# A change to a kernel

A Trainium2 kernel in Tile for eight cores. Each change is traced through the code before it is run; then its result is given, and at the end why.

## The reference

~~~python
import math
import jax, jax.numpy as jnp
from jax import lax
import numpy as np
D_MODEL = 1024
BATCH = 1
SEQ = 512
DEPTH = 2
N_MIXERS = 2
N_CONV = (DEPTH + 1) // 2
N_ATTN = DEPTH // 2
CONV_WIDTH = 31
N_HEADS = 16
HEAD_DIM = D_MODEL // N_HEADS
BLOCK_Q = 128
PEER_HEADS = 8
PEER_DQ = 256
PEER_DQH = PEER_DQ // 2
N_KEYS = 128
N_EXPERTS = N_KEYS * N_KEYS
PEER_TOPK = 16
PEER_CHUNK = 128
ADA_CHUNKS = 6
EPS = 1e-6
kernel_name = 'hybrid_conv_stickbreak_peer_adaln'
def _rmsnorm(x, g):
    x32 = x.astype(jnp.float32)
    y = x32 * lax.rsqrt(jnp.mean(x32 * x32, axis=-1, keepdims=True) + EPS)
    return y.astype(x.dtype) * g
def _layernorm(x, g, b):
    x32 = x.astype(jnp.float32)
    mu = jnp.mean(x32, axis=-1, keepdims=True)
    var = jnp.mean(jnp.square(x32 - mu), axis=-1, keepdims=True)
    y = (x32 - mu) * lax.rsqrt(var + EPS)
    return y.astype(x.dtype) * g + b
def _conformer_conv(h, w_in, b_in, w_dw, b_dw, ln_g, ln_b, w_out, b_out):
    a, gate = jnp.split(h @ w_in + b_in, 2, axis=-1)
    u = a * jax.nn.sigmoid(gate)
    u = lax.conv_general_dilated(
        u, w_dw[:, None, :], window_strides=(1,),
        padding=[(CONV_WIDTH - 1, 0)],
        dimension_numbers=('NWC', 'WIO', 'NWC'),
        feature_group_count=D_MODEL) + b_dw
    u = jax.nn.silu(_layernorm(u, ln_g, ln_b))
    return u @ w_out + b_out
def _stick_breaking_attention(h, w_qkv, w_o):
    B, S, _ = h.shape
    qkv = (h @ w_qkv).reshape(B, S, 3, N_HEADS, HEAD_DIM)
    q = jnp.transpose(qkv[:, :, 0], (0, 2, 1, 3))
    k = jnp.transpose(qkv[:, :, 1], (0, 2, 1, 3))
    v = jnp.transpose(qkv[:, :, 2], (0, 2, 1, 3))
    scale = 1.0 / math.sqrt(HEAD_DIM)
    outs = []
    for blk in range(S // BLOCK_Q):
        q0 = blk * BLOCK_Q
        kend = q0 + BLOCK_Q
        qb = q[:, :, q0:kend]
        kb = k[:, :, :kend]
        vb = v[:, :, :kend]
        z = jnp.einsum('bhqd,bhkd->bhqk', qb, kb).astype(jnp.float32) * scale
        t_idx = q0 + jnp.arange(BLOCK_Q)[:, None]
        s_idx = jnp.arange(kend)[None, :]
        mask = s_idx < t_idx
        log_beta = jax.nn.log_sigmoid(z)
        log_1m = jnp.where(mask, -jax.nn.softplus(z), 0.0)
        log_w = log_beta + lax.cumsum(log_1m, axis=3, reverse=True) - log_1m
        a = jnp.where(mask, jnp.exp(log_w), 0.0).astype(vb.dtype)
        outs.append(jnp.einsum('bhqk,bhkd->bhqd', a, vb))
    o = jnp.concatenate(outs, axis=2)
    o = jnp.transpose(o, (0, 2, 1, 3)).reshape(B, S, N_HEADS * HEAD_DIM)
    return o @ w_o
def _peer(h, w_q, sub_keys, u_tab, v_tab):
    B, S, D = h.shape
    T = B * S
    hf = h.reshape(T, D)
    q = (hf @ w_q).reshape(T, PEER_HEADS, 2, PEER_DQH)
    s = jnp.einsum('thcd,hcnd->thcn', q, sub_keys).astype(jnp.float32)
    top_s, top_i = lax.top_k(s, PEER_TOPK)
    cand = (top_s[:, :, 0, :, None] + top_s[:, :, 1, None, :]).reshape(
        T, PEER_HEADS, PEER_TOPK * PEER_TOPK)
    best_s, best_c = lax.top_k(cand, PEER_TOPK)
    i1 = jnp.take_along_axis(top_i[:, :, 0], best_c // PEER_TOPK, axis=-1)
    i2 = jnp.take_along_axis(top_i[:, :, 1], best_c % PEER_TOPK, axis=-1)
    experts = i1 * N_KEYS + i2
    gates = jax.nn.softmax(best_s, axis=-1).astype(h.dtype)
    n_chunk = T // PEER_CHUNK
    hk = PEER_HEADS * PEER_TOPK
    xs = hf.reshape(n_chunk, PEER_CHUNK, D)
    es = experts.reshape(n_chunk, PEER_CHUNK, hk)
    gs = gates.reshape(n_chunk, PEER_CHUNK, hk)
    def chunk(args):
        xc, ec, gc = args
        u_sel = u_tab[ec]
        act = jax.nn.gelu(jnp.einsum('tkd,td->tk', u_sel, xc), approximate=False) * gc
        return jnp.einsum('tk,tkd->td', act, v_tab[ec])
    y = lax.map(chunk, (xs, es, gs))
    return y.reshape(B, S, D)
def setup_float32(seed: int = 0) -> dict:
    key = jax.random.key(0)
    ks = jax.random.split(key, 24)
    D = D_MODEL
    n = jax.random.normal
    f = jnp.float32
    inv = D ** -0.5
    return {
        'x': n(ks[0], (BATCH, SEQ, D), f),
        'c': n(ks[1], (BATCH, D), f),
        'ada_w': n(ks[2], (DEPTH, D, ADA_CHUNKS * D), f) * (0.5 * inv),
        'ada_b': n(ks[3], (DEPTH, ADA_CHUNKS * D), f) * 0.01,
        'norm_mix_g': 1.0 + 0.02 * n(ks[4], (DEPTH, D), f),
        'norm_ffn_g': 1.0 + 0.02 * n(ks[5], (DEPTH, D), f),
        'cv_w_in': n(ks[6], (N_CONV, D, 2 * D), f) * inv,
        'cv_b_in': n(ks[7], (N_CONV, 2 * D), f) * 0.01,
        'cv_w_dw': n(ks[8], (N_CONV, CONV_WIDTH, D), f) * CONV_WIDTH ** -0.5,
        'cv_b_dw': n(ks[9], (N_CONV, D), f) * 0.01,
        'cv_ln_g': 1.0 + 0.02 * n(ks[10], (N_CONV, D), f),
        'cv_ln_b': n(ks[11], (N_CONV, D), f) * 0.01,
        'cv_w_out': n(ks[12], (N_CONV, D, D), f) * inv,
        'cv_b_out': n(ks[13], (N_CONV, D), f) * 0.01,
        'sb_w_qkv': n(ks[14], (N_ATTN, D, 3 * N_HEADS * HEAD_DIM), f) * inv,
        'sb_w_o': n(ks[15], (N_ATTN, N_HEADS * HEAD_DIM, D), f) * (N_HEADS * HEAD_DIM) ** -0.5,
        'pk_w_q': n(ks[16], (DEPTH, D, PEER_HEADS * PEER_DQ), f) * inv,
        'pk_keys': n(ks[17], (DEPTH, PEER_HEADS, 2, N_KEYS, PEER_DQH), f) * PEER_DQH ** -0.5,
        'pk_u': n(ks[18], (DEPTH, N_EXPERTS, D), f) * inv,
        'pk_v': n(ks[19], (DEPTH, N_EXPERTS, D), f),
        'final_g': 1.0 + 0.02 * n(ks[20], (D,), f),
    }
def reference_float32(x, c, ada_w, ada_b, norm_mix_g, norm_ffn_g, cv_w_in, cv_b_in, cv_w_dw,
              cv_b_dw, cv_ln_g, cv_ln_b, cv_w_out, cv_b_out, sb_w_qkv, sb_w_o,
              pk_w_q, pk_keys, pk_u, pk_v, final_g):
    c_act = jax.nn.silu(c)
    for i in range(DEPTH):
        mod = (c_act @ ada_w[i] + ada_b[i])[:, None, :]
        sh1, sc1, g1, sh2, sc2, g2 = jnp.split(mod, ADA_CHUNKS, axis=-1)
        h = _rmsnorm(x, norm_mix_g[i]) * (1.0 + sc1) + sh1
        j = i // N_MIXERS
        if i % N_MIXERS == 0:
            m = _conformer_conv(h, cv_w_in[j], cv_b_in[j], cv_w_dw[j], cv_b_dw[j],
                                cv_ln_g[j], cv_ln_b[j], cv_w_out[j], cv_b_out[j])
        else:
            m = _stick_breaking_attention(h, sb_w_qkv[j], sb_w_o[j])
        x = x + g1 * m
        h = _rmsnorm(x, norm_ffn_g[i]) * (1.0 + sc2) + sh2
        x = x + g2 * _peer(h, pk_w_q[i], pk_keys[i], pk_u[i], pk_v[i])
    return _rmsnorm(x, final_g)
_drawn_inputs = setup_float32
def setup_float32(seed=0):
    import zlib
    import numpy as np
    out = dict(_drawn_inputs(seed))
    spreads = {}
    factors = {'norm_mix_g': 2.736,
     'cv_b_in': 4.221,
     'cv_b_dw': 3.205,
     'cv_ln_g': 2.922,
     'cv_ln_b': 4.126,
     'cv_b_out': 3.014,
     'final_g': 2.939}
    for name, (base, spread) in spreads.items():
        noise = np.random.default_rng([zlib.crc32(name.encode()), seed]).standard_normal(out[name].shape)
        drawn = base * np.exp(spread * noise) if base else spread * noise
        out[name] = __import__('jax').numpy.asarray(drawn.astype(out[name].dtype))
    for name, factor in factors.items():
        out[name] = (out[name] * factor).astype(out[name].dtype)
    return out
def setup_inputs():
    return {k: jnp.asarray(v).astype(jnp.bfloat16) for k, v in setup_float32(0).items()}
def reference(**inputs):
    out = reference_float32(**{k: v.astype(jnp.float32) for k, v in inputs.items()})
    return jax.tree.map(lambda v: v.astype(jnp.bfloat16), out)
~~~

## The kernel

This version passes the check below. Parts that the changes do not touch are left out, as marked.

~~~python
from concourse import mybir
import concourse.bass as bass
BF = mybir.dt.bfloat16
F16 = mybir.dt.float16
F32 = mybir.dt.float32
I32 = mybir.dt.int32
ALU = mybir.AluOpType
ACTF = mybir.ActivationFunctionType
AX = mybir.AxisListType
ET = mybir.EngineType
S8 = ("core_a", "core_b", "hbm")
GROUPS = [list(range(8))]
EPS = 1e-6
NEG = -3.0e38
SYNC = mybir.DependencyInfo(mybir.DependencyClass.Sync, mybir.DependencyReason.DATA)
def input_shard_spec():
    return {
        "c": (None, S8),
        "ada_w": (None, S8, None),
        "cv_w_dw": (None, None, S8),
        "cv_b_dw": (None, S8),
        "pk_w_q": (None, None, S8),
        "pk_keys": (None, S8, None, None, None),
        "pk_u": (None, S8, None),
        "pk_v": (None, S8, None),
    }
def kernel(tc, ins, outs):
    nc = tc.nc
    out = outs[0]
    V, A, P, T, SP = nc.vector, nc.scalar, nc.gpsimd, nc.tensor, nc.sync
# ... lines 31 to 35 left out
    ):
        def psum(dt=F32, n=None):
            return pp.tile([128, n or (512 if dt == F32 else 1024)], dt, name="ps", tag="ps")
        def exchange(dst, src, **kw):
            with tc.collective(replica_groups=GROUPS, shared_outs=[dst], sems=1) as cc:
                inc = cc.remote_dma_broadcast_einops(dst, src, remote_sem=cc.sems[0], **kw)
                cc.wait_inc(cc.sems[0], inc, acquire=[dst], expected_ns=2500)
        def reduce_exchange(dst, src, pattern):
            with tc.collective(replica_groups=GROUPS, shared_ins=[src], shared_outs=[dst], sems=1) as cc:
                inc = cc.remote_dma_broadcast_einops(dst, src, remote_sem=cc.sems[0], reduce=pattern, op=ALU.add)
                cc.wait_inc(cc.sems[0], inc, acquire=[dst], acquire_for_writing=[src], expected_ns=2500)
        def bc(ap, shape, axis):
            return ap.unsqueeze(axis).to_broadcast(shape)
        flight = []
        def load(out_, in_, depth=2):
            i = SP.dma_start(out=out_, in_=in_)
            if len(flight) >= depth:
                tc.add_manual_dep(i.ins, flight[-depth].ins.name, SYNC, reason="bound the loads in flight")
            flight.append(i)
            return i
        vgm = big.tile([16, 128], BF, name="vgm", offset=65536)
        vgf = big.tile([16, 128], BF, name="vgf", offset=65792)
        vr = cp.tile([34, 128], BF, name="vr")
        vw = cp.tile([32, 128], BF, name="vw")
        cT = cp.tile([128, 1], BF, name="cT")
        def rows(ap):
            return ap.rearrange("(r q) -> r q", q=128)
        A.dma_start(out=cT[:], in_=ins["c"][0, :].rearrange("(p o) -> p o", o=1))
        csig = cp.tile([128, 1], F32, name="csig")
        adab = cp.tile([96, 128], BF, name="adab")
# ... lines 66 to 74 left out
        ada = [big.tile([128, 6144], BF, name=f"ada{l}", offset=81920 + 12288 * l) for l in range(2)]
        def load_ada(l, *parts):
            for i in parts:
                load(ada[l][:, 1024 * i:1024 * i + 1024], ins["ada_w"][l, :, 1024 * i:1024 * i + 1024], depth=3)
        xt = [cp.tile([128, 2, 1024], BF, name=f"xt{h}", tag="ob", bufs=2) for h in range(2)]
        win = big.tile([128, 8, 256], BF, name="win", offset=24576)
        winm = big.tile([128, 8, 256], F16, name="winm", offset=61440)
        xs = [big.tile([32, 1024], BF, name=f"xs{h}", offset=28672 + 2048 * h) for h in range(2)]
        def load_x(h):
            for i in range(2):
                load(xt[h][:, i, :], ins["x"][0, 256 * h + 128 * i:256 * h + 128 * i + 128, :], depth=3)
        load_ada(0, 0, 1)
        load_x(0)
        for g in (1, 0):
            for k in (0, 4):
                load(win[:, k:k + 4, 128 * g:128 * g + 128], ins["cv_w_in"][0, 128 * k:128 * k + 512, bass.ds(pid * 128 + 1024 * g, 128)].rearrange("(k p) f -> p k f", p=128), depth=3)
            if g == 1:
                SP.dma_start(out=vr[32:34, :], in_=ins["cv_b_in"][0].rearrange("(g q) -> g q", q=1024)[:, bass.ds(pid * 128, 128)])
                for (r0, v) in ((0, ins["cv_ln_g"][0, :]), (8, ins["cv_ln_b"][0, :]), (16, ins["cv_b_out"][0, :]), (24, ins["final_g"][:])):
                    SP.dma_start(out=vr[r0:r0 + 8, :], in_=rows(v))
        P.memset(winm[:, 0, 0:1], 0.0)
        load_x(1)
        load_ada(0, 2, 3, 4, 5)
        wo, wq, kn, nat, vt, UT = {}, {}, {}, {}, {}, {}
        RA, RB = 0, 32768
        def load_wo(m, src):
            wo[m] = big.tile([128, 8, 1024], BF, name=f"wo{m}", offset=65536)
            for k in range(8):
                load(wo[m][:, k, :], src[128 * k:128 * k + 128, :], depth=2 if m else 3)
        def load_routing(l):
            wq[l] = cp.tile([128, 8, 256], BF, name="wq")
            for k in (0, 4):
                load(wq[l][:, k:k + 4, :], ins["pk_w_q"][l, 128 * k:128 * k + 512, :].rearrange("(k p) f -> p k f", p=128), depth=2 if l else 3)
            kn[l] = cp.tile([128, 2, 128], BF, name="kn")
            SP.dma_start(out=kn[l][:], in_=ins["pk_keys"][l, 0].rearrange("c n d -> n c d"))
        def load_u(l, *tiles):
            for a in tiles:
                nat[l, a] = big.tile([128, 1024], BF, name=f"nat{l}{a}", offset=(RA if l else RB) + 2048 * a)
                load(nat[l, a][:], ins["pk_u"][l, 128 * a:128 * a + 128, :], depth=2 if l else 3)
        def load_v(l):
            for a in range(16):
                vt[l, a] = big.tile([128, 1024], BF, name=f"vt{l}{a}", offset=(RA if l else RB) + 2048 * a)
                load(vt[l, a][:], ins["pk_v"][l, 128 * a:128 * a + 128, :])
# ... lines 118 to 125 left out
        onesf = cp.tile([128, 128], F32, name="onesf")
        P.memset(onesf[:], 1.0)
        id16 = cp.tile([128, 128], F16, name="id16")
        P.affine_select(out=id16[:], in_=onesf[:], pattern=[[-1, 128]], compare_op=ALU.is_equal, fill=0.0, base=0, channel_multiplier=1)
        idb = cp.tile([128, 128], BF, name="idb")
        V.tensor_copy(idb[:], id16[:])
        mean16 = cp.tile([128, 128], F16, name="mean16")
        V.memset(mean16[:], 1.0 / 1024.0)
        meanb = cp.tile([128, 128], BF, name="meanb")
        V.memset(meanb[:], 1.0 / 1024.0)
        epsc = cp.tile([128, 1], F32, name="epsc")
        P.memset(epsc[:], -0.5)
        u = cp.tile([128, 544], F16, name="u")
        V.memset(u[:, 0:32], 0.0)
        ca = cp.tile([128, 1], F16, name="ca")
        va = cp.tile([128, 128], F32, name="va")
        vc = cp.tile([128, 34], F32, name="vc")
        vwc = cp.tile([128, 32], F32, name="vwc")
        gmix = [va[:, 8 * l:8 * l + 8] for l in range(2)]
        gffn = [va[:, 16 + 8 * l:24 + 8 * l] for l in range(2)]
        lng, lnb, bout, fing = vc[:, 0:8], vc[:, 8:16], vc[:, 16:24], vc[:, 24:32]
        bin0, bin1, wdw, bdw = vc[:, 32:33], vc[:, 33:34], vwc[:, 0:31], vwc[:, 31:32]
        SH = [128, 8, 32]
        def flat(ap):
            return ap.rearrange("p a b -> p (a b)")
        def rsqrt(y, v, n):
            t = cp.tile([128, n], F32, name=f"nt{n}", tag=f"nt{n}", bufs=2)
            w = cp.tile([128, n], F32, name=f"nw{n}", tag=f"nw{n}", bufs=2)
            V.tensor_scalar(out=y.bitcast(I32), in0=v.bitcast(I32), scalar1=-0.5, scalar2=1597463007.0, op0=ALU.mult, op1=ALU.add)
            V.tensor_tensor(out=t[:], in0=y, in1=y, op=ALU.mult)
            V.tensor_scalar(out=y, in0=y, scalar1=0.37480021, scalar2=None, op0=ALU.mult)
            V.tensor_tensor(out=t[:], in0=t[:], in1=v, op=ALU.mult)
            V.scalar_tensor_tensor(out=w[:], in0=t[:], scalar=-3.337006270686025, in1=t[:], op0=ALU.add, op1=ALU.mult)
            V.scalar_tensor_tensor(out=y, in0=w[:], scalar=5.005098142192727, in1=y, op0=ALU.add, op1=ALU.mult)
        M = [None, None]
        msums = {}
        def mod_sums(l, j0, j1, i0=None, i1=None):
            i0, i1 = (j0, j1) if i0 is None else (i0, i1)
            pm = psum()
            if (l, j0) not in msums:
                msums[l, j0] = cp.tile([128, 8 * (j1 - j0)], F32, name=f"ms{l}{j0}")
            for b in range(8 * i0, 8 * i1):
                T.matmul(pm[:, b:b + 1], ada[l][:, 128 * b:128 * b + 128], ca[:], start=b == 8 * i0, stop=True, skip_group_check=True)
            (V.tensor_copy if j0 else A.copy)(msums[l, j0][:, 8 * (i0 - j0):8 * (i1 - j0)], pm[:, 8 * i0:8 * i1])
        def mod_send(l, j0, j1):
            mg = cp.tile([128, 8, 8 * (j1 - j0)], F32, name=f"mg{l}{j0}", tag="mg")
            exchange(mg[:], msums[l, j0][:], repeat="R p j -> S p R j")
            msums[l, j0] = mg
        def mod_use(l, j0, j1):
            mg = msums[l, j0]
            if j0 == 0:
                M[l] = cp.tile([128, 6, 8], F32, name=f"m{l}")
            m = M[l][:, j0:j1, :]
            V.tensor_reduce(out=flat(m), in_=mg[:].rearrange("p r j -> p j r"), axis=AX.X, op=ALU.add)
            V.tensor_tensor(out=flat(m), in0=flat(m), in1=va[:, 32 + 48 * l + 8 * j0:32 + 48 * l + 8 * j1], op=ALU.add)
            for (j, g) in ((1, gmix[l]), (4, gffn[l])):
                if j0 <= j < j1:
                    V.scalar_tensor_tensor(out=M[l][:, j, :], in0=M[l][:, j, :], scalar=1.0, in1=g, op0=ALU.add, op1=ALU.mult)
        def mod(l, name):
            return M[l][:, ("b1", "a1", "g1", "b2", "a2", "g2").index(name), :]
        kT = {}
        def transpose_keys(l):
            kT[l] = cp.tile([128, 2, 128], BF, name="kT")
            ps = psum(BF)
            for c in range(2):
                T.transpose(ps[:, 128 * c:128 * c + 128], kn[l][:, c, :], idb[:])
            V.tensor_copy(flat(kT[l][:]), ps[:, 0:256])
        def transpose_u(l, *tiles):
            for a in tiles:
                UT[l, a] = big.tile([128, 1024], BF, name=f"UT{l}{a}", offset=(RB if l else RA) + 2048 * a)
                ps = psum(BF)
                for c in range(8):
                    T.transpose(ps[:, 128 * c:128 * c + 128], nat[l, a][:, 128 * c:128 * c + 128], idb[:])
                eng = V.tensor_copy if a in ((0, 11, 13, 15) if l else (4, 6, 8)) else A.copy
                eng(UT[l, a][:], ps[:])
        def rstd_of(h, sqb, eng=None):
            pv = psum()
            for k in range(8):
                T.matmul(pv[:, 0:32], meanb[:], sqb[:, k, :], start=k == 0, stop=k == 7)
            ve = cp.tile([128, 32], F32, name=f"ve{h}")
            V.tensor_scalar(out=ve[:], in0=pv[:, 0:32], scalar1=EPS, scalar2=None, op0=ALU.add)
            rs = cp.tile([128, 32], F32, name=f"rs{h}")
            if eng is P:
                P.tensor_tensor(out=rs[:], in0=ve[:], in1=epsc[:].to_broadcast([128, 32]), op=ALU.pow)
            else:
                rsqrt(rs[:], ve[:], 32)
            return rs
        xres = [cp.tile(SH, F32, name=f"xres{h}") for h in range(2)]
        sqx = [cp.tile(SH, BF, name=f"sqx{h}") for h in range(2)]
        xa = [cp.tile(SH, F32, name=f"xa{h}") for h in range(2)]
        hall = [None, None]
        def residual(h, pz, g, j0, j1, square=None):
            n = j1 - j0
            d = cp.tile([128, 8, 32], F32, name=f"dres{h}")
            V.tensor_tensor(out=d[:, j0:j1, :], in0=pz[:, 0:32 * n].rearrange("p (a b) -> p a b", b=32), in1=bc(g[:, j0:j1], [128, n, 32], 2), op=ALU.mult)
            V.tensor_tensor(out=xres[h][:, j0:j1, :], in0=xres[h][:, j0:j1, :], in1=d[:, j0:j1, :], op=ALU.add)
            if square is A:
                A.activation(flat(sqx[h][:, j0:j1, :]), flat(xres[h][:, j0:j1, :]), ACTF.Square)
            else:
                V.tensor_tensor(out=sqx[h][:, j0:j1, :], in0=xres[h][:, j0:j1, :], in1=xres[h][:, j0:j1, :], op=ALU.mult)
        def project_residual(h, src, w, g1, square=None):
            pj = psum()
            for j in range(8):
                for k in range(8):
                    T.matmul(pj[:, 32 * j:32 * j + 32], w[:, k, 128 * j:128 * j + 128], src[:, k, :], start=k == 0, stop=k == 7)
            residual(h, pj, g1, 0, 8, square)
        def normed_gather(h, a, b, mid=None, eng=None):
            V.tensor_tensor(out=xa[h][:], in0=xres[h][:], in1=bc(a, SH, 2), op=ALU.mult)
            if mid:
                mid()
            r = rstd_of(h, sqx[h], eng)
            V.tensor_tensor(out=xa[h][:], in0=xa[h][:], in1=bc(r[:], SH, 1), op=ALU.mult)
            hm = cp.tile(SH, F16, name=f"hm{h}")
            V.tensor_tensor(out=hm[:], in0=xa[h][:], in1=bc(b, SH, 2), op=ALU.add)
            t = cp.tile([128, 8, 256], F16, name=f"hall{h}")
            exchange(t[:], flat(hm[:]), repeat="R p f -> S p R f")
            v = t[:].rearrange("p r (c t) -> p r c t", t=32)
            hall[h] = lambda c: v[:, :, c, :]
        ssq = cp.tile([128, 4], F32, name="ssq")
        rst = cp.tile([128, 4], F32, name="rst")
        fr = [cp.tile([128, 7, 128], F32, name=f"fr{h}", tag="oa", bufs=2) for h in range(2)]
        bb = cp.tile([128, 2], F32, name="bb")
        b1h = cp.tile([128, 8], F16, name="b1h")
        xT = [big.tile([128, 8, 256], BF, name=f"xT{h}", offset=16384 + 4096 * h) for h in range(2)]
        diag = big.tile([128, 31, 128], BF, name="diag", offset=106496)
        gb = cp.tile([128, 8], F32, name="gb")
        def diagonals(eng, k0, k1):
            for k in range(k0, k1):
                if eng is A:
                    A.mul(diag[:, k, :], idb[:], wdw[:, k:k + 1])
                else:
                    V.tensor_scalar(out=diag[:, k, :], in0=idb[:], scalar1=wdw[:, k:k + 1], scalar2=None, op0=ALU.mult)
        def conv_norm(h, tiles=(0, 1)):
            junk = [cp.tile([128, 1024], F16, name="junk", tag="gs", bufs=2) for _ in range(2)]
            s = ssq[:, 2 * h:2 * h + 2]
            for i in tiles:
                A.activation(junk[i][:], xt[h][:, i, :], ACTF.Square, scale=1.0 / 32.0, accum_out=s[:, i:i + 1])
        def conv_rstd(h):
            s = ssq[:, 2 * h:2 * h + 2]
            P.tensor_scalar(out=s, in0=s, scalar1=EPS, scalar2=None, op0=ALU.add)
            P.tensor_tensor(out=rst[:, 2 * h:2 * h + 2], in0=s, in1=epsc[:].to_broadcast([128, 2]), op=ALU.pow)
        def conv_rows(h):
            ps = psum()
            for i in range(2):
                V.tensor_scalar(out=fr[h][:, i, :], in0=idb[:], scalar1=rst[:, 2 * h + i:2 * h + i + 1], scalar2=None, op0=ALU.mult)
                T.matmul(ps[:, 128 * i:128 * i + 128], onesf[:], fr[h][:, i, :], start=True, stop=True)
            A.copy(fr[h][:, 2:4, :], ps[:, 0:256].rearrange("p (a b) -> p a b", b=128))
        def conv_transpose(h, mid=None):
            for i, eng in ((0, A.copy if h else V.tensor_copy), (1, V.tensor_copy)):
                ps = psum(BF)
                for c in range(8):
                    T.transpose(ps[:, 128 * c:128 * c + 128], xt[h][:, i, 128 * c:128 * c + 128], idb[:])
                eng(xT[h][:, :, 128 * i:128 * i + 128], ps[:].rearrange("p (c t) -> p c t", t=128))
                if i == 0 and mid:
                    mid()
        def conv_weights(g):
            for k in range(8):
                s = slice(128 * g, 128 * g + 128)
                if k % 4 == 3:
                    A.mul(winm[:, k, s], win[:, k, s], mod(0, "a1")[:, k:k + 1])
                else:
                    V.tensor_scalar(out=winm[:, k, s], in0=win[:, k, s], scalar1=mod(0, "a1")[:, k:k + 1], scalar2=None, op0=ALU.mult)
        def conv_bias():
            ps = psum()
            for g in range(2):
                for k in range(8):
                    T.matmul(ps[:, g:g + 1], win[:, k, 128 * g:128 * g + 128], b1h[:, k:k + 1], start=k == 0, stop=k == 7)
            V.tensor_tensor(out=bb[:], in0=ps[:, 0:2], in1=vc[:, 32:34], op=ALU.add)
        pg = {}
        def conv_in(h, g):
            pg[g] = psum()
            for n1, k in enumerate((0, 1, 2, 4, 5, 3, 6, 7)):
                T.matmul(pg[g][:, 0:256], winm[:, k, 128 * g:128 * g + 128], xT[h][:, k, :], start=n1 == 0, stop=n1 == 7)
        def conv_scaled(h, g):
            dst = flat(fr[h][:, 4:6, :]) if g else sg2[h]
            V.tensor_tensor(out=dst, in0=pg[g][:, 0:256], in1=flat(fr[h][:, 2:4, :]), op=ALU.mult)
            if g:
                A.activation(dst, dst, ACTF.Sigmoid, bias=bb[:, 1:2])
            else:
                V.scalar_tensor_tensor(out=u[:, 32 + 256 * h:288 + 256 * h], in0=dst, scalar=bb[:, 0:1], in1=flat(fr[h][:, 4:6, :]), op0=ALU.add, op1=ALU.mult)
        sg2 = [flat(fr[h][:, 0:2, :]) for h in range(2)]
        cvr = {}
        dw = {}
        def conv_dw(h, k0=0, k1=31):
            if k0 == 0:
                dw[h] = psum()
            pc = dw[h]
            for k in range(k0, k1):
                T.matmul(pc[:, 0:256], diag[:, k, :], u[:, 256 * h + 2 + k:256 * h + 258 + k], start=k == 0, stop=k == 30)
            if k1 < 31:
                return
            cvs = cp.tile([128, 256], F16, name=f"cvs{h}")
            A.activation(cvs[:], pc[:, 0:256], ACTF.Identity, bias=bdw)
            cvr[h] = cp.tile(SH, F16, name=f"cvr{h}")
            exchange(cvr[h][:], cvs[:].rearrange("p (s t) -> p s t", t=32), rearrange="R p S f -> S p R f")
        xsT = {}
        def conv_residual_in(h):
            ps = psum(BF)
            xsT[h] = ps
            for k in range(8):
                T.transpose(ps[:, 32 * k:32 * k + 32], xs[h][:, 128 * k:128 * k + 128], idb[0:32, 0:32])
        def conv_residual_add(h):
            ps = xsT[h]
            V.tensor_tensor(out=xres[h][:], in0=ps[:, 0:256].rearrange("p (a b) -> p a b", b=32), in1=bc(gb[:], SH, 2), op=ALU.add)
        xc, yh = {}, {}
        def conv_ln_mean(h):
            pmu = psum()
            for k in range(8):
                T.matmul(pmu[:, 0:32], mean16[:], cvr[h][:, k, :], start=k == 0, stop=k == 7)
            xc[h] = xa[h]
            V.tensor_tensor(out=xc[h][:], in0=cvr[h][:], in1=bc(pmu[:, 0:32], SH, 1), op=ALU.subtract)
            A.activation(flat(sqx[h][:]), flat(xc[h][:]), ACTF.Square)
            V.tensor_tensor(out=xc[h][:], in0=xc[h][:], in1=bc(lng, SH, 2), op=ALU.mult)
        def conv_ln_norm(h, mid=None):
            rs = rstd_of(h, sqx[h])
            if mid:
                mid()
            V.tensor_tensor(out=xc[h][:], in0=xc[h][:], in1=bc(rs[:], SH, 1), op=ALU.mult)
        def conv_ln_act(h, mid=None):
            V.tensor_tensor(out=xc[h][:], in0=xc[h][:], in1=bc(lnb, SH, 2), op=ALU.add)
            if mid:
                mid()
            ysg = cp.tile(SH, F32, name=f"dres{h}")
            A.activation(flat(ysg[:]), flat(xc[h][:]), ACTF.Sigmoid)
            yh[h] = cp.tile(SH, F16, name=f"hm{h}")
            V.tensor_tensor(out=yh[h][:], in0=xc[h][:], in1=ysg[:], op=ALU.mult)
        iota7 = cp.tile([128, 128], I32, name="iota7")
        code = cp.tile([128, 2, 69], I32, name="code")
        iotan = cp.tile([128, 128, 16], F16, name="iotan")
        nones = cp.tile([128, 128], F16, name="nones")
        ntri = cp.tile([128, 128], F16, name="ntri")
        cmask = cp.tile([128, 128], F16, name="cmask")
        nmask = cp.tile([128, 128], F16, name="nmask")
        def late_constants():
            P.iota(code[:, :, 0:32], pattern=[[0, 2], [16, 2], [1, 16]], base=0, channel_multiplier=0)
            P.iota(code[:, :, 32:47], pattern=[[0, 2], [16, 3], [1, 5]], base=32, channel_multiplier=0)
            P.iota(code[:, :, 47:69], pattern=[[0, 2], [16, 11], [1, 2]], base=80, channel_multiplier=0)
            for g in range(4):
                P.iota(iotan[:, 32 * g:32 * g + 32, :], pattern=[[1, 32], [0, 16]], base=32 * g, channel_multiplier=0, allow_small_or_imprecise_dtypes=True)
            P.memset(nones[:], -1.0)
            P.affine_select(out=ntri[:], in_=nones[:], pattern=[[-1, 128]], compare_op=ALU.is_ge, fill=0.0, base=0, channel_multiplier=1)
            P.affine_select(out=cmask[:], in_=onesf[:], pattern=[[1, 128]], compare_op=ALU.is_gt, fill=0.0, base=0, channel_multiplier=-1)
            P.tensor_scalar(out=nmask[:], in0=cmask[:], scalar1=1.0, scalar2=60000.0, op0=ALU.subtract, op1=ALU.mult)
        sk, tops, best, rt, RT, onehot, act, gr, yr = {}, {}, {}, {}, {}, {}, {}, {}, {}
        def scores(l, h, fill):
# ... lines 371 to 374 left out
            qT = cp.tile([128, 2, 256], F16, name=f"qT{h}")
            A.copy(flat(qT[:]), pq[:])
            fill()
            sk[h] = cp.tile([128, 4, 128], F32, name=f"sk{h}")
# ... lines 379 to 385 left out
        def choose(l, h):
            tops = cp.tile([128, 2, 2, 16], F32, name=f"tops{h}")
# ... lines 388 to 394 left out
            cand = cp.tile([128, 2, 69], F32, name=f"cand{h}")
            for (i0, ni, nj, s0) in ((0, 2, 16, 0), (2, 3, 5, 32), (5, 11, 2, 47)):
                shp = [128, 2, ni, nj]
                V.tensor_tensor(
                    out=cand[:, :, s0:s0 + ni * nj].rearrange("p h (i j) -> p h i j", j=nj),
                    in0=bc(tops[:, :, 0, i0:i0 + ni], shp, 3), in1=bc(tops[:, :, 1, 0:nj], shp, 2), op=ALU.add)
            V.scalar_tensor_tensor(out=cand[:].bitcast(I32), in0=cand[:].bitcast(I32), scalar=-256, in1=code[:], op0=ALU.bitwise_and, op1=ALU.bitwise_or)
            best = cp.tile([128, 2, 16], F32, name=f"best{h}")
            ti = cp.tile([128, 2, 2, 16], I32, name=f"ti{h}")
            tif = cp.tile([128, 2, 2, 16], F16, name=f"tif{h}")
# ... lines 405 to 412 left out
            rt[h] = cp.tile([128, 3, 32], F16, name=f"rt{h}")
            df = cp.tile([128, 2, 16], F32, name=f"df{h}")
            V.tensor_tensor(out=df[:], in0=best[:], in1=best[:, :, 0:1].to_broadcast([128, 2, 16]), op=ALU.subtract)
            ex = cp.tile([128, 2, 16], F32, name=f"ex{h}")
            A.activation(flat(ex[:]), flat(df[:]), ACTF.Exp)
            rk = cp.tile([128, 2, 32], I32, name=f"rk{h}")
# ... lines 419 to 421 left out
            rkf = cp.tile([128, 2, 32], F16, name=f"rkf{h}")
            V.tensor_copy(rkf[:], rk[:])
            shp = [128, 2, 16, 16]
            ohr = [cp.tile(shp, F16, name=f"ohr{c}") for c in range(2)]
# ... lines 426 to 429 left out
            zs = cp.tile([128, 2], F32, name=f"zs{h}")
            V.tensor_reduce(out=zs[:], in_=ex[:], axis=AX.X, op=ALU.add)
            for c in range(2):
                with nc.allow_low_precision(reason="sum of one nonzero integer below 128"):
                    V.tensor_reduce(out=rt[h][:, 1 + c, :].rearrange("p (h k) -> p h k", k=16), in_=ohr[c][:].rearrange("p h r k -> p h k r"), axis=AX.X, op=ALU.add)
            rz = cp.tile([128, 2], F32, name=f"rz{h}")
            V.reciprocal(rz[:], zs[:])
            V.tensor_tensor(out=rt[h][:, 0, :].rearrange("p (a b) -> p a b", b=16), in0=ex[:], in1=bc(rz[:], [128, 2, 16], 2), op=ALU.mult)
        def send_choices(l, h):
            pr = psum(F16)
            for v in range(3):
                for i in range(2):
                    T.transpose(pr[0:16, 0:768].rearrange("p (s v t) -> p s v t", v=3, t=32)[:, 4 * i:4 * i + 4, v, :], rt[h][:, v, 16 * i:16 * i + 16], id16[:])
            rs16 = cp.tile([16, 8, 96], F16, name="rs16")
            V.tensor_copy(flat(rs16[:]), pr[0:16, 0:768])
            RT[h] = cp.tile([128, 96], F16, name=f"RT{h}")
            exchange(RT[h][:], rs16[:], rearrange="R k S f -> S (R k) f")
        def onehots(l, h):
            gate, i1v, i2v = RT[h][:, 0:32], RT[h][:, 32:64], RT[h][:, 64:96]
            i1i = cp.tile([128, 2, 32], I32, name="i1i")
            ob = [cp.tile([128, 128, 16], F16, name="ob", tag="ob", bufs=2) for _ in range(2)]
# ... lines 451 to 455 left out
            i1f = cp.tile([128, 2, 32], F16, name="i1f")
            V.tensor_copy(i1f[:], i1i[:])
            ohi = cp.tile([128, 16, 32], F16, name="ohi")
            olo = cp.tile([128, 8, 32], F16, name="olo")
# ... lines 460 to 463 left out
            for p in range(2):
                if p:
                    V.tensor_tensor(out=ob[p][:], in0=iotan[:], in1=bc(i2v[:, 16:32], shp, 1), op=ALU.is_equal)
                oa = cp.tile(shp, F16, name="oa", tag="oa", bufs=2)
# ... lines 468 to 472 left out
        def gates(l, h, p):
            ob, oa = onehot[h, p]
            gs = cp.tile([128, 8, 16, 16], F16, name="gs", tag="gs", bufs=2)
# ... lines 476 to 482 left out
            if p == 0:
                gr[h] = big.tile([128, 2, 8, 16, 16], F16, name=f"gr{l}{h}", offset=98304 + 8192 * h)
            exchange(gr[h][:, p].rearrange("p r i t -> p r (i t)"), gs[:].rearrange("p r i t -> p r (i t)"), rearrange="R p S f -> S p R f")
        def expert_in(l, h, p):
            if p == 0:
                act[h] = big.tile([128, 16, 256], F16, name=f"act{l}{h}", offset=81920 + 8192 * h)
            pu = psum()
            for b in range(2):
                for c in range(8):
                    T.matmul(pu[:, 256 * b:256 * b + 256], UT[l, 2 * p + b][:, 128 * c:128 * c + 128], hall[h](c), start=c == 0, stop=c == 7)
            A.activation(flat(act[h][:, 2 * p:2 * p + 2, :]), pu[:], ACTF.Gelu)
        def weigh(l, h):
            for a in range(0, 16, 2):
                for b in range(2):
                    av = act[h][:, a + b, :].rearrange("p (s q t) -> p s q t", q=2, t=16)
                    V.tensor_tensor(out=av, in0=av, in1=gr[h][:, :, :, a + b, :].rearrange("p q s t -> p s q t"), op=ALU.mult)
        def expert_out(l, h, j, n, last):
            yp = yr[h, "out"] if (h, "out") in yr else None
            if yp is None:
                yp = cp.tile([128, 8, 4, 32], F16, name="yp", tag=f"yp{h}", bufs=1 + h)
# ... lines 503 to 520 left out
            if last:
# ... lines 522 to 524 left out
                if summed:
                    t = cp.tile([128, 32 * m], F16, name=f"yq{h}", tag=f"yq{h}", bufs=2)
                    reduce_exchange(t[:], src, "R p S f -> S p f")
                else:
                    t = cp.tile([128, 8, 32 * m], F16, name=f"yr{h}", tag=f"yr{h}", bufs=2)
# ... lines 530 to 532 left out
        def reduce_out(l, h, j0):
            t, m, summed = yr[h, "in", j0]
            pz = t
            if not summed:
                pz = psum()
                for r in range(8):
                    T.matmul(pz[:, 0:32 * m], id16[:], t[:, r, :], start=r == 0, stop=r == 7)
            residual(h, pz, mod(l, "g2"), j0, j0 + m)
        qk, vv, zt, spt, et = {}, {}, {}, {}, {}
        wqkv = cp.tile([128, 8, 384], BF, name="wqkv")
        attn_off = [98304]
        def attn_tile(cols, name):
            t = big.tile([128, cols], F16, name=name, offset=attn_off[0])
            attn_off[0] += 2 * cols
            return t
        def attn_qkv(h):
# ... lines 549 to 558 left out
            vT = cp.tile([128, 256], F16, name="vT")
# ... lines 560 to 565 left out
        def blocks(h):
            own = [(2 * h, 0, 256, 0), (2 * h + 1, 256, 128, 128)]
            return [own] if h == 0 else [[(0, 0, 256, 0), (1, 256, 256, 0)], own]
# ... lines 569 to 597 left out
        def attn_values(h):
            oT = cp.tile([128, 256], F16, name=f"cvs{h}")
            for hd in range(2):
                lo = 64 * hd
                po = psum()
                flatb = [(b, x) for b, bl in enumerate(blocks(h)) for x in bl]
                for n1, (b, (s, c0, n, t0)) in enumerate(flatb):
                    T.matmul(po[lo:lo + 64, t0:256], vv[s // 2][:, 128 * (s % 2) + lo:128 * (s % 2) + lo + 64], et[h, hd, b][:, c0:c0 + n], start=n1 == 0, stop=n1 == len(flatb) - 1, skip_group_check=True)
                V.tensor_copy(oT[lo:lo + 64, :], po[lo:lo + 64, 0:256])
            orr[h] = cp.tile(SH, F16, name=f"cvr{h}")
            exchange(orr[h][:], oT[:].rearrange("p (s t) -> p s t", t=32), rearrange="R p S f -> S p R f")
        pfin = {}
        idf = big.tile([128, 128], F32, name="idf", offset=65536)
        same = big.tile([128, 4, 32], F32, name="same", offset=66048)
        fgt = big.tile([128, 2, 128], BF, name="fgt", offset=66560)
        def output_constants():
            P.affine_select(out=idf[:], in_=onesf[:], pattern=[[-1, 128]], compare_op=ALU.is_equal, fill=0.0, base=0, channel_multiplier=1)
            V.tensor_reduce(out=same[:, 0, :], in_=idf[:].rearrange("p (j t) -> p t j", t=32), axis=AX.X, op=ALU.add)
            V.tensor_scalar(out=same[:, 0, :], in0=same[:, 0, :], scalar1=1.0 / 1024.0, scalar2=None, op0=ALU.mult)
            V.tensor_copy(same[:, 1:4, :], bc(same[:, 0, :], [128, 3, 32], 1))
            for j in range(4):
                SP.dma_start(out=fgt[32 * j:32 * j + 32, :, :], in_=ins["final_g"][:].rearrange("(q j p) -> j q p", j=4, p=128)[j].unsqueeze(0).to_broadcast([32, 2, 128]))
        def output_begin(h):
            for q in range(2):
                pfin[h, q] = psum()
                T.matmul(pfin[h, q][:, 0:128], flat(xres[h][:, 4 * q:4 * q + 4, :]), idf[:], start=True, stop=False, skip_group_check=True)
        def output_add(h, j0):
            t, m, summed = yr[h, "in", j0]
            q, lo = j0 // 4, 32 * (j0 % 4)
            dst = pfin[h, q][lo:lo + 32 * m, 0:128]
            for r in range(1 if summed else 8):
                T.matmul(dst, t[:] if summed else t[:, r, :], id16[:], start=False, stop=True, skip_group_check=True)
        fss = {}
        def output_squares(h, q):
            if q == 0:
                fss[h] = cp.tile([128, 2], F32, name=f"fss{h}")
            sq = cp.tile([128, 128], F32, name=f"fsq{h}", tag="junkf", bufs=1)
            A.activation(sq[:], pfin[h, q][:, 0:128], ACTF.Square, accum_out=fss[h][:, q:q + 1])
        def output(h):
            pm = psum()
            for q in range(2):
                T.matmul(pm[:, 0:1], flat(same[:]), fss[h][:, q:q + 1], start=q == 0, stop=q == 1)
            ve = cp.tile([128, 1], F32, name=f"fve{h}")
            V.tensor_scalar(out=ve[:], in0=pm[:, 0:1], scalar1=EPS, scalar2=None, op0=ALU.add)
            rs = cp.tile([128, 1], F32, name=f"frs{h}")
            P.tensor_tensor(out=rs[:], in0=ve[:], in1=epsc[:], op=ALU.pow)
            os_ = [cp.tile([128, 128], BF, name=f"os{h}{q}", tag=f"os{q}", bufs=1) for q in range(2)]
            oall = [big.tile([32, 8, 4, 128], BF, name=f"oall{h}{q}", offset=32768 + 16384 * h + 8192 * q) for q in range(2)]
            for q in range(2):
                V.scalar_tensor_tensor(out=os_[q][:], in0=pfin[h, q][:, 0:128], scalar=rs[:], in1=fgt[:, q, :], op0=ALU.mult, op1=ALU.mult)
            with tc.collective(replica_groups=GROUPS, shared_outs=[o[:] for o in oall], sems=2) as cc:
                inc = [cc.remote_dma_broadcast_einops(oall[q][:], os_[q][:], remote_sem=cc.sems[q], repeat="R (j t) f -> S t R j f", sizes={"t": 32}) for q in range(2)]
                for q in range(2):
                    cc.wait_inc(cc.sems[q], inc[q], acquire=[oall[q][:]], expected_ns=2500)
            for q in range(2):
                SP.dma_start(out=out[0, 256 * h:256 * h + 256, 512 * q:512 * q + 512].rearrange("(r t) d -> t r d", t=32), in_=oall[q][:].rearrange("t r j f -> t r (j f)"))
        def warm(n):
            ps = psum()
            for _ in range(n):
                T.matmul(ps[:, 0:128], mean16[:], mean16[:], start=True, stop=True)
        with tc.manual_schedule(engines={ET.PE}):
            with tc.manual_schedule(engines={ET.Activation, ET.DVE, ET.Pool}):
                V.tensor_tensor(out=ca[:], in0=csig[:], in1=cT[:], op=ALU.mult)
                mod_sums(0, 0, 2)
                mod_send(0, 0, 2)
                def vectors():
                    ps = psum(BF)
                    T.transpose(ps[:, 0:16], vgm[:], idb[0:16, 0:16])
                    T.transpose(ps[:, 32:128], adab[:], idb[0:96, 0:96])
                    conv_norm(0, (0,))
                    A.copy(va[:, 0:16], ps[:, 0:16])
                    A.copy(va[:, 32:128], ps[:, 32:128])
                    mod_use(0, 0, 2)
                    V.tensor_copy(b1h[:], mod(0, "b1"))
                conv_transpose(0, vectors)
                conv_norm(0, (1,))
                ps = psum(BF)
                T.transpose(ps[:, 0:32], vw[:], idb[0:32, 0:32])
                T.transpose(ps[:, 32:48], vgf[:], idb[0:16, 0:16])
                V.tensor_copy(vwc[:], ps[:, 0:32])
                V.tensor_copy(va[:, 16:32], ps[:, 32:48])
                conv_rstd(0)
                for k in range(15, 31, 4):
                    P.tensor_tensor(out=diag[:, k:k + 4, :], in0=bc(idb[:], [128, 4, 128], 1), in1=bc(wdw[:, k:k + 4], [128, 4, 128], 2), op=ALU.mult)
                P.iota(iota7[:], pattern=[[1, 128]], base=0, channel_multiplier=0)
                warm(8)
                conv_weights(1)
                conv_in(0, 1)
                conv_rows(0)
                ps = psum(BF)
                T.transpose(ps[:, 0:34], vr[:], idb[0:34, 0:34])
                conv_weights(0)
                V.tensor_copy(vc[:], ps[:, 0:34])
                conv_bias()
                conv_scaled(0, 1)
                conv_in(0, 0)
                diagonals(A, 9, 15)
                diagonals(V, 0, 5)
                conv_scaled(0, 0)
                conv_transpose(1)
                warm(6)
                diagonals(V, 5, 9)
                conv_norm(1)
                conv_rstd(1)
                conv_dw(0)
                conv_in(1, 1)
                conv_rows(1)
                conv_scaled(1, 1)
                conv_in(1, 0)
                conv_scaled(1, 0)
                mod_sums(0, 2, 6)
                conv_residual_in(0)
                conv_ln_mean(0)
                mod_send(0, 2, 6)
                conv_dw(1, 0, 4)
                conv_ln_norm(0)
                conv_dw(1, 4, 27)
                def mid():
                    mod_use(0, 2, 6)
                    V.tensor_tensor(out=gb[:], in0=bout, in1=mod(0, "g1"), op=ALU.mult)
                conv_ln_act(0, mid)
                conv_dw(1, 27, 31)
                conv_residual_add(0)
                project_residual(0, yh[0], wo[0], mod(0, "g1"), A)
                conv_residual_in(1)
                normed_gather(0, mod(0, "a2"), mod(0, "b2"), lambda: transpose_u(0, 0, 1))
                conv_residual_add(1)
                transpose_u(0, 2, 3)
                conv_ln_mean(1)
                transpose_u(0, 4)
                transpose_keys(0)
                transpose_u(0, 5, 6)
                conv_ln_norm(1)
                transpose_u(0, 7, 8)
                conv_ln_act(1)
                late_constants()
            def peer_start(l, hooks):
                scores(l, 0, lambda: expert_in(l, 0, 0))
                if 3 not in hooks or l:
                    choose(l, 0)
                for p in range(6):
                    if p:
                        expert_in(l, 0, p)
                    if p in hooks:
                        hooks[p]()
            def peer_front(l):
                expert_in(l, 0, 6)
                if l == 0:
                    mod_sums(1, 0, 6, 2, 4)
                    expert_in(l, 0, 7)
                send_choices(l, 0)
                onehots(l, 0)
                if l == 0:
                    mod_sums(1, 0, 6, 4, 6)
                else:
                    expert_in(l, 0, 7)
                scores(l, 1, lambda: expert_in(l, 1, 0))
                choose(l, 1)
                if l == 0:
                    mod_send(1, 0, 6)
                    mod_use(1, 0, 6)
                expert_in(l, 1, 1)
                gates(l, 0, 0)
                expert_in(l, 1, 2)
                gates(l, 0, 1)
                expert_in(l, 1, 3)
                expert_in(l, 1, 4)
                expert_in(l, 1, 5)
                if l == 0:
                    send_choices(l, 1)
                weigh(l, 0)
                expert_in(l, 1, 6)
                if l == 1:
                    send_choices(l, 1)
                onehots(l, 1)
                expert_in(l, 1, 7)
            def peer_out_a(l):
                expert_out(l, 0, 0, 2, False)
                gates(l, 1, 0)
                expert_out(l, 0, 2, 2, True)
                gates(l, 1, 1)
                expert_out(l, 0, 4, 2, False)
                weigh(l, 1)
                expert_out(l, 0, 6, 2, True)
            def hook0():
                transpose_u(0, 9, 10)
            def hook1():
                project_residual(1, yh[1], wo[0], mod(0, "g1"))
                transpose_u(0, 11)
            def hook2():
                normed_gather(1, mod(0, "a2"), mod(0, "b2"))
                choose(0, 0)
                transpose_u(0, 12, 13)
# ... lines 791 to 832 left out
            def finish_attention():
                project_residual(1, orr[1], wo[1], mod(1, "g1"))
            def both_sums():
                attn_sums(1, 0)
                attn_sums(1, 1)
# ... lines 838 to 863 left out
~~~

## The check

Each version is built for the chip and then run in the instruction-level simulator with its race detector on. The run must end, and the outputs must be finite and agree with the reference within bounds. A version can fail by a data race, a semaphore race, a deadlock, NaN or inf, wrong values, a read of memory that it has not written, or a refusal by the build. The simulator fills memory that was never written with NaN and refuses most reads of bytes that still belong to an earlier tile. Tile gives a tile its slot at its first write; tiles of one tag take their slots in the order in which the code first writes them, while other ready work may be reordered; a deadlock over slots is found when the kernel is built. The race detector takes semaphore waits and drains, with what follows from them, as order. Queue order serves between TensorE's matmuls and transposes, except in the row-tile case below; on another engine it does not order a compute instruction's write after an earlier compute instruction's read, whatever the distance. It also counts as data races, when nothing orders them, two engines on one PSUM bank and 32-partition quadrant, reads included; two matmuls from different row tiles of one tiling mode into one bank and quadrant; and two Pool instructions in which different Q7 cores both read or both write the same 16 partitions, the cores being counted from each operand's start partition. A wait on an engine's compute instruction covers its earlier compute instructions. Most reads of SBUF or PSUM bytes last written under another tensor's name are refused, padding included.

## Change 1, to the kernel above

~~~diff
--- before.py
+++ after.py
@@ -264,11 +264,13 @@
             s = ssq[:, 2 * h:2 * h + 2]
             P.tensor_scalar(out=s, in0=s, scalar1=EPS, scalar2=None, op0=ALU.add)
             P.tensor_tensor(out=rst[:, 2 * h:2 * h + 2], in0=s, in1=epsc[:].to_broadcast([128, 2]), op=ALU.pow)
-        def conv_rows(h):
+        def conv_rows(h, mid=None):
             ps = psum()
             for i in range(2):
                 V.tensor_scalar(out=fr[h][:, i, :], in0=idb[:], scalar1=rst[:, 2 * h + i:2 * h + i + 1], scalar2=None, op0=ALU.mult)
                 T.matmul(ps[:, 128 * i:128 * i + 128], onesf[:], fr[h][:, i, :], start=True, stop=True)
+            if mid:
+                mid()
             A.copy(fr[h][:, 2:4, :], ps[:, 0:256].rearrange("p (a b) -> p a b", b=128))
         def conv_transpose(h, mid=None):
             for i, eng in ((0, A.copy if h else V.tensor_copy), (1, V.tensor_copy)):
@@ -285,12 +287,11 @@
                     A.mul(winm[:, k, s], win[:, k, s], mod(0, "a1")[:, k:k + 1])
                 else:
                     V.tensor_scalar(out=winm[:, k, s], in0=win[:, k, s], scalar1=mod(0, "a1")[:, k:k + 1], scalar2=None, op0=ALU.mult)
-        def conv_bias():
+        def conv_bias(g):
             ps = psum()
-            for g in range(2):
-                for k in range(8):
-                    T.matmul(ps[:, g:g + 1], win[:, k, 128 * g:128 * g + 128], b1h[:, k:k + 1], start=k == 0, stop=k == 7)
-            V.tensor_tensor(out=bb[:], in0=ps[:, 0:2], in1=vc[:, 32:34], op=ALU.add)
+            for k in range(8):
+                T.matmul(ps[:, 0:1], win[:, k, 128 * g:128 * g + 128], b1h[:, k:k + 1], start=k == 0, stop=k == 7)
+            V.tensor_tensor(out=bb[:, g:g + 1], in0=ps[:, 0:1], in1=vc[:, 32 + g:33 + g], op=ALU.add)
         pg = {}
         def conv_in(h, g):
             pg[g] = psum()
@@ -674,23 +675,25 @@
                 ps = psum(BF)
                 T.transpose(ps[:, 0:32], vw[:], idb[0:32, 0:32])
                 T.transpose(ps[:, 32:48], vgf[:], idb[0:16, 0:16])
-                V.tensor_copy(vwc[:], ps[:, 0:32])
-                V.tensor_copy(va[:, 16:32], ps[:, 32:48])
                 conv_rstd(0)
+                warm(8)
+                conv_weights(1)
+                def small():
+                    V.tensor_copy(vwc[:], ps[:, 0:32])
+                    V.tensor_copy(va[:, 16:32], ps[:, 32:48])
+                    V.tensor_copy(vc[:], psr[:, 0:34])
+                    conv_weights(0)
+                conv_in(0, 1)
+                psr = psum(BF)
+                T.transpose(psr[:, 0:34], vr[:], idb[0:34, 0:34])
+                conv_rows(0, small)
                 for k in range(15, 31, 4):
                     P.tensor_tensor(out=diag[:, k:k + 4, :], in0=bc(idb[:], [128, 4, 128], 1), in1=bc(wdw[:, k:k + 4], [128, 4, 128], 2), op=ALU.mult)
                 P.iota(iota7[:], pattern=[[1, 128]], base=0, channel_multiplier=0)
-                warm(8)
-                conv_weights(1)
-                conv_in(0, 1)
-                conv_rows(0)
-                ps = psum(BF)
-                T.transpose(ps[:, 0:34], vr[:], idb[0:34, 0:34])
-                conv_weights(0)
-                V.tensor_copy(vc[:], ps[:, 0:34])
-                conv_bias()
+                conv_bias(1)
                 conv_scaled(0, 1)
                 conv_in(0, 0)
+                conv_bias(0)
                 diagonals(A, 9, 15)
                 diagonals(V, 0, 5)
                 conv_scaled(0, 0)
@@ -703,15 +706,14 @@
                 conv_in(1, 1)
                 conv_rows(1)
                 conv_scaled(1, 1)
+                conv_residual_in(0)
+                conv_ln_mean(0)
                 conv_in(1, 0)
                 conv_scaled(1, 0)
                 mod_sums(0, 2, 6)
-                conv_residual_in(0)
-                conv_ln_mean(0)
                 mod_send(0, 2, 6)
-                conv_dw(1, 0, 4)
                 conv_ln_norm(0)
-                conv_dw(1, 4, 27)
+                conv_dw(1, 0, 27)
                 def mid():
                     mod_use(0, 2, 6)
                     V.tensor_tensor(out=gb[:], in0=bout, in1=mod(0, "g1"), op=ALU.mult)
~~~

### Trace

1. Hunks in order.
- `conv_rows` gains `mid`, called after its matmuls and before the `A.copy` out of its PSUM tile.
- `conv_bias(g)` handles one column: PSUM `ps[:, 0:1]`, `bb[:, g:g+1]`, `vc[:, 32+g:33+g]`.
- The copies to `vwc`, `va[:, 16:32]` and `vc`, with `conv_weights(0)`, go into `small`, run inside `conv_rows(0, small)`. `vr` is transposed to a new name, `psr`. The Pool `diag` loop and `iota7` move after it. `conv_bias` is split around `conv_in(0, 0)`.
- `conv_residual_in(0)` and `conv_ln_mean(0)` move before `conv_in(1, 0)`. `conv_dw(1, 0, 4)` and `conv_dw(1, 4, 27)` become `conv_dw(1, 0, 27)` after `conv_ln_norm(0)`.

2. Which tile does `small` read as `ps`? It closes over the outer name, last bound by `ps = psum(BF)` ahead of the `vw` transpose. `conv_rows` binds its own local `ps`, which does not alter the outer one. The new transpose is bound to `psr`, so the outer name is not rebound before the call, and `psr` is bound and written before `conv_rows(0, small)`. The copies therefore read columns 0:32 (`vw`), 32:48 (`vgf`) and `psr` 0:34 (`vr`), all written by the transposes under those tiles.

3. First readers of the moved writes. `vwc` feeds the Pool `diag` loop, now after `conv_rows(0, small)`; `diagonals(A, 9, 15)` and `diagonals(V, 0, 5)` are later still. Loop values k = 15, 19, 23, 27 cover 15..30, while A covers 9..14 and V covers 0..4 and 5..8: all 31 taps are written before `conv_dw(0)`. `va[:, 16:32]` is `gffn`; `mod_use(0, 0, 2)` takes only j=1, thus `gmix` in columns 0:16, and `va[:, 32:48]`. The first use of `gffn` is `mod_use(0, 2, 6)`, much later. `vc` is first read by `conv_bias(1)`, after `small`. Each read is recorded after its write, so Tile makes the semaphore.

4. `conv_bias(1)` runs eight matmuls, k=0 start, k=3 middle, k=7 stop, into one column of its own bank, and adds `vc[:, 33:34]`, which is `bin1`. `conv_bias(0)` adds `vc[:, 32:33]`. Row 32 of `vr` holds g=0 of `cv_b_in` and row 33 holds g=1, so the indices agree. `conv_scaled(0, 1)` reads `bb[:, 1:2]` after `conv_bias(1)`; `conv_scaled(0, 0)` reads `bb[:, 0:1]` after `conv_bias(0)`. For h=1 both columns exist. VectorE with one PSUM input and one SBUF input writing fp32 SBUF is legal: the Trainium skill's PSUM page allows at most one tensor input from PSUM.

5. Does `conv_in(0, 0)` see its weights? It reads `winm[:, k, 0:128]`, written by `conv_weights(0)` inside `small`: k=3 and 7 by A, the rest by V. They precede it in code. `conv_weights(1)` precedes `conv_in(0, 1)` for columns 128:256. The scalars come from `mod(0, "a1")`, made in `vectors`.

6. PSUM slots. All users share tag `ps`; first writes on PE run in code order under the manual schedule. Through the first block the live tiles are `ps`, the `warm` tile (no reader, freed after its matmuls), `pg[1]`, `psr` and the `conv_rows` tile: five at most. `conv_bias(1)` would be a sixth, but `small`'s V copies free `ps` and `psr` without needing it. The pool's bufs line is left out; the PSUM page gives eight banks. If fewer were given, could PE block the V work that frees a slot? The `psr` transpose is the last PSUM write needed before `small`; with `warm` freed that needs three slots. Elsewhere the code holds `pfin[0, 0]`, `pfin[0, 1]`, possibly both halves' `pfin`, plus working tiles, so three is below what the kernel already uses.

7. Could engine order form a cycle? PE: `conv_in(0, 1)`, `psr`, the row matmuls. V: `conv_weights(1)`, two `fr` scalings, `small`. A: its `conv_weights(1)` share, then k=3 and 7 of g=0, then the row copy. Pool: `conv_rstd(0)` before the `diag` work that awaits `vwc`. V's scaling needs `rst`, ahead of `diag` on Pool. No engine waits for something queued behind itself. `small` needs `win` g=0 and `vr`, whose loads are printed and depend on nothing later than `conv_rows`.

8. Tail hunk. `conv_residual_in(0)` writes `xsT[0]`, held until `conv_residual_add(0)`; `conv_ln_mean(0)` takes `pmu`, freed by its subtract. Then come `pg[0]`, the `mod_sums` tile, `pv`, and `dw[1]`. Each is consumed promptly apart from `xsT[0]` and `dw[1]`, so slots suffice. `cvr[0]` is bound in `conv_dw(0)`, whose exchange comes earlier; every core has sent before waiting, and collectives keep the order cvr0, then `mod_send(0, 2, 6)`.

9. `conv_ln_mean(0)` writes `xa[0]` and `sqx[0]`; between it and `conv_ln_norm(0)` the inserted `conv_in(1, 0)`, `conv_scaled(1, 0)` and `mod_sums` touch neither. `conv_scaled(1, 0)` writes `u[:, 288:544]`, read by `conv_dw(1)` afterwards. The first `conv_dw(1)` call has k0=0, so it allocates `dw[1]`; k=0 starts, k=26 ends the first call, and the kept `conv_dw(1, 27, 31)` runs 27..30 with stop at 30 into the same tile. The tap count is 31 and no other matmul enters that bank.

10. A load cycle? `winm` spans 61440..65536, the place of `nat` 14 and 15, so those loads await `conv_in(1, 0)`, which now follows `conv_residual_in(0)` on PE. If `xs` were loaded behind `nat` 14 through the `flight` chain, PE and the loads would wait on each other. The `xs` load is in lines left out (118 to 125 or earlier), so this stays unseen and carries no finding. `vgm` and `vgf`, under `wo[0]`, are read by transposes that did not move. `xs` at 28672..32768 is overlaid by `UT` 14 and 15, transposed only later.

11. Forecast: every moved read follows its writer, bias columns and taps line up, and slots suffice. The riskiest new access is `small` reading `ps`, closed by the separate name `psr = psum(BF)`. The residual doubts are the unprinted `xs` load order and pool size. A pass is expected.

Verdict before the run: it passes the check (chance of passing: 86 in 100).

### Result

The version passed the check.

## Why change 1 passed

A near version gave wrong values:

~~~text
AssertionError: relative error 1.593312e-01 > 2e-2
assert 0.15933118874874722 < 0.02
~~~

From that version to this one:

~~~diff
--- before.py
+++ after.py
@@ -676,6 +676,4 @@
                 T.transpose(ps[:, 0:32], vw[:], idb[0:32, 0:32])
                 T.transpose(ps[:, 32:48], vgf[:], idb[0:16, 0:16])
-                psr = psum(BF)
-                T.transpose(psr[:, 0:34], vr[:], idb[0:34, 0:34])
                 conv_rstd(0)
                 warm(8)
@@ -687,4 +685,6 @@
                     conv_weights(0)
                 conv_in(0, 1)
+                psr = psum(BF)
+                T.transpose(psr[:, 0:34], vr[:], idb[0:34, 0:34])
                 conv_rows(0, small)
                 for k in range(15, 31, 4):
@@ -715,5 +715,4 @@
                 conv_ln_norm(0)
                 conv_dw(1, 0, 27)
-                conv_dw(1, 4, 27)
                 def mid():
                     mod_use(0, 2, 6)
~~~

The kernel stays right because each of the 31 depthwise taps enters `dw[1]` exactly once. `conv_dw(1, 0, 27)` opens the PSUM tile under `if k0 == 0`, issues k=0 with `start=k == 0` and runs to 26. `conv_dw(1, 27, 31)` issues 27..30 and stops at k=30.

The near version kept `conv_dw(1, 4, 27)` after `conv_dw(1, 0, 27)`. Its 23 taps, k=4..26, went into the same tile with start false. By the Trainium skill's PSUM page, a matmul without `first_mm` adds where the written bit is set, so those taps counted twice for half 1. Everything was ordered and finite, which fits the message: relative error 1.593312e-01 > 2e-2. Deleting that line is the difference that removes the error; the rule is code arithmetic plus that page.

The renamed transpose is also sound: `small` closes over the outer `ps`, which holds `vw` and `vgf`, and over `psr`; the `ps` in `conv_rows` is local. All of `small`'s writes to `vwc`, `vc` and `winm` are traced ahead of their first readers, so Tile orders them. In `conv_bias(g)` each half writes its own column of `bb` before `conv_scaled(0, g)` reads it. Chip behaviour: not run.

The trace in hindsight. The forecast was right. Step 9 decided it: 0..26 then 27..30 gives 31 taps in one tile, the very count the near version broke. Steps 2 to 5 closed the name, writer and column risks. Step 6 rested on a guess about the pool size, including which `pfin` tiles are live together; step 10 left the `xs` load order open, and its remark that `UT` 14 and 15 are transposed only later also rests on left-out lines. The pass settles that slots suffice and that no load cycle arises in this build.

To carry over. When split accumulation calls such as `conv_dw` are merged or moved, list the taps of every remaining call and check that each one runs exactly once in the same PSUM tile, for `conv_dw` between its one start and one stop.
